# A change to a kernel

A Trainium2 kernel in raw Bass. Each change is traced through the code before it is run; then its result is given, and at the end why.

## The inputs

From the reference program:

~~~python
D_MODEL = 1024
BATCH = 1
SEQ = 256
DEPTH = 2
SSM_WIDTH = D_MODEL // 2
SSM_GROUP = 16
SSM_GROUPS = SSM_WIDTH // SSM_GROUP
SSM_STATE = 64
ATTN_WIDTH = D_MODEL - SSM_WIDTH
ATTN_HEAD_DIM = 64
ATTN_HEADS = ATTN_WIDTH // (2 * ATTN_HEAD_DIM)
IN_COLS = SSM_WIDTH + 3 * ATTN_WIDTH
D_FF = 2752
N_EXPERTS = 8
TOP_K = 2
D_FF_EXPERT = 3584
N_DENSE = (DEPTH + 1) // 2
N_MOE = DEPTH // 2
Q_BLOCK = 128
NORM_EPS = 1e-6
STEP_MIN = 1e-3
STEP_MAX = 1e-1
kernel_name = "hymba_style_s5_diffattn_moe_encoder"
~~~

The reference program's inputs, by name, type and shape:

~~~text
x: float32 [1, 256, 1024]
g_mix: float32 [2, 1024]
w_in: float32 [2, 1024, 2048]
ssm_lambda_re: float32 [2, 2, 32, 64]
ssm_lambda_im: float32 [2, 2, 32, 64]
ssm_log_step: float32 [2, 2, 32]
ssm_b_re: float32 [2, 2, 32, 64, 16]
ssm_b_im: float32 [2, 2, 32, 64, 16]
ssm_c_re: float32 [2, 2, 32, 16, 64]
ssm_c_im: float32 [2, 2, 32, 16, 64]
ssm_d: float32 [2, 512]
w_glu: float32 [2, 512, 512]
b_glu: float32 [2, 512]
g_ssm_out: float32 [2, 512]
lambda_q1: float32 [2, 64]
lambda_k1: float32 [2, 64]
lambda_q2: float32 [2, 64]
lambda_k2: float32 [2, 64]
g_subln: float32 [2, 128]
w_out: float32 [2, 1024, 1024]
g_ffn: float32 [2, 1024]
dense_w_gate: float32 [1, 1024, 2752]
dense_w_up: float32 [1, 1024, 2752]
dense_w_down: float32 [1, 2752, 1024]
w_router: float32 [1, 1024, 8]
b_router: float32 [1, 8]
moe_w_gate: float32 [1, 8, 1024, 3584]
moe_w_up: float32 [1, 8, 1024, 3584]
moe_w_down: float32 [1, 8, 3584, 1024]
g_final: float32 [1024]
~~~

## The kernel

This version passes the check below. Parts that the changes do not touch are left out, as marked.

~~~python
import math
from contextlib import ExitStack
import numpy as np
import concourse.bass as bass
from concourse import mybir
ALU = mybir.AluOpType
ACT = mybir.ActivationFunctionType
F32 = mybir.dt.float32
F32R = mybir.dt.float32r
I32 = mybir.dt.int32
AX = mybir.AxisListType
P = 128
D = 1024
KT = D // P
SEQ = 256
TT = SEQ // P
DEPTH = 2
SW = 512
FT = SW // P
GROUP, STATE = 16, 64
NG = SW // GROUP
GP = NG // 2
ST = GP * 2
HEADS, HD = 4, 64
DFF, DFF_E, NE = 2752, 3584, 8
HC = 2 * P
NC_D = -(-DFF // HC)
NC_E = DFF_E // HC
PIECE = 4 * 2 * HC
RING = 6
AHEAD = 4
SKIP = 3
CAP = P
EPS = 1e-6
ROUND = 1.5 * 2.0 ** 23
INV2PI = 1.0 / (2.0 * math.pi)
TWOPI = 6.283185
GELU_C = math.sqrt(2.0 / math.pi)
LINIT = [0.8 - 0.6 * math.exp(-0.3 * i) for i in range(DEPTH)]
SLOPES = [2.0 ** (-8.0 * (h + 1) / HEADS) for h in range(HEADS)]
C_ID, C_ONE, C_TRI, C_DIST, C_T, C_SLOT, C_E8 = 0, 128, 256, 384, 896, 1152, 1280
C_N = 1296
Q_GMIX, Q_GFFN, Q_D, Q_BGLU, Q_GSSM, Q_GSUB, Q_LRE, Q_LIM, Q_LS, Q_LQ, Q_BR = 0, 8, 16, 20, 24, 28, 29, 61, 93, 125, 381
Q_N = Q_BR + NE
ZQKV_AT = (0, 1, 2, 4, 6, 8)
HEAD_AT = [9 + 4 * h for h in range(HEADS)]
ATN_AT = [HEAD_AT[2 * b + 1] + 6 for b in range(HEADS // 2)]
T_EXP, T_PROBS, T_TURN, T_OUT = 2, 3, 4, 5
def beside(i):
    work = []
    for h in range(HEADS):
        at = i - HEAD_AT[h]
        if at == 0:
            work += [(f"map{h}.{m}", "D") for m in range(2)]
        elif at == T_TURN:
            work.append((f"turn{h}", "A"))
        elif at == T_OUT:
            work.append((f"head{h}", "A"))
    for b, first in enumerate(ATN_AT):
        if i == first:
            work.append((f"oms{b}", "A"))
        if first <= i < first + 4:
            n = 2 * (i - first)
            work += [(f"atn{2 * b + k // 4}.{k % 4}", "D") for k in (n, n + 1)]
    return work
UNITS = ([("norm", "D"), ("norm", "A")] * 2 + [("zu", "A")] * 2 + [("zqkv", "A")] * 6
         + [w for i in range(ST) for w in beside(i)] + [("glu", "A")] * 2 + [("out", "D")] * 4 + [("fnorm", "D"), ("fnorm", "A")] * 2)
UL = len(UNITS)
FIRST = {}
for _i, (_s, _) in enumerate(UNITS):
    FIRST.setdefault(_s, _i)
RING0, RINGN = 4, 4
SCATTER = (4, 5, 7, 4)
def unit(l, stage, k=0):
    return l * UL + FIRST[stage] + k
def emptied(u):
    who = UNITS[u % UL][1]
    return who, (u // UL) * sum(w == who for _, w in UNITS) + sum(w == who for _, w in UNITS[:u % UL + 1])
def added_here(i):
    return i <= ZQKV_AT[-1]
N_ADDED = sum(added_here(i) for i in range(ST))
def bank(u):
    return RING0 + u % RINGN
def pieces_before(m):
    return 3 * NC_D + 3 * NC_E * m
def encoder(nc, x, consts, rows, params, bmat, cmat, wmix, wglu, wrouter, wffn, out):
    with ExitStack() as ctx:
        scope = [ctx]
        def sb(name, shape, dt=F32):
            return scope[0].enter_context(nc.sbuf_tensor(name, shape, dt))
        def sem(name):
            return ctx.enter_context(nc.semaphore(name))
        ps = ctx.enter_context(nc.psum_tensor("ps", [P, 8, 512], F32))
        X = sb("X", [P, TT, D])
        hn = sb("hn", [P, TT, D])
        hT = sb("hT", [P, KT, SEQ])
        raw = sb("raw", [P, RING, PIECE])
        cst = sb("cst", [P, C_N])
        par = sb("par", [P, DEPTH, Q_N])
        wr = sb("wr", [P, KT, NE])
        rt = sb("rt", [P, 8, TT, NE])
        cnt = sb("cnt", [1, NE], I32)
        col = sb("col", [P, 96])
        scope[0] = ExitStack()
        wh = sb("wh", [P, RING, PIECE], F32R)
        wl = sb("wl", [P, RING, PIECE], F32R)
        xh = sb("xh", [P, KT, SEQ], F32R)
        xl = sb("xl", [P, KT, SEQ], F32R)
        hidh = sb("hidh", [P, 2, SEQ], F32R)
        hidl = sb("hidl", [P, 2, SEQ], F32R)
        hv = sb("hv", [P, 2, HC])
        pick = sb("pick", [P, 2, TT, CAP])
        wT = sb("wT", [P, SEQ])
        ybuf = sb("ybuf", [P, D])
        scope[0].close()
        scope[0] = ctx
        mixw = sb("mixw", [P, 2, KT, 512])
        bw = sb("bw", [P, FT, 2, 2, P])
        small = sb("small", [P, 16, ST])
        cw = sb("cw", [P, 2, ST, 32])
        work = sb("work", [P, 33 * SEQ])
        def part(at, *shape):
            names = "abcd"[:len(shape)]
            sizes = dict(zip(names, shape))
            flat = work[:, at * SEQ:at * SEQ + math.prod(shape) * SEQ]
            return flat.rearrange(f"p ({' '.join(names)} t) -> p {' '.join(names)} t", **sizes)
        phase = part(0, 2)
        turns = part(2, 2, 2)
        trig = part(6, 3, 3)
        ri1 = part(15, 2)
        ri2 = part(17, 2)
        st = part(19, 3, 2)
        ro = part(25, 2, 2, 2)
        S = hn[:, 0].rearrange("p (m q t) -> p m q t", m=2, q=TT)
        A = hn[:, 1].rearrange("p (h q t) -> p h q t", h=2, q=TT)
        AT = hT[:, 0:4].rearrange("p (h k) t -> p h k t", h=2)
        osq = hT[:, 4:8].rearrange("p (k a) t -> p k a t", k=2)
        uT = sb("uT", [P, FT, SEQ])
        qk = sb("qk", [P, 2, HEADS, SEQ])
        qT, kT = qk[:, 0], qk[:, 1]
        wg = qk[:].rearrange("p a (f b) t -> p (a f) (b t)", b=2)
        v = sb("v", [P, TT, 512])
        cat = sb("cat", [P, KT, SEQ])
        yt = sb("yt", [P, FT, SEQ])
        yq = sb("yq", [P, FT, SEQ])
        th = sb("th", [P, FT, SEQ])
        craw = cat[:].rearrange("p (r a) (b n) -> p r (a b) n", r=2, n=32)
        ctmp = yt[:].rearrange("p a (b n) -> p (a b) n", n=32)
        ident = cst[:, C_ID:C_ID + P]
        ones = cst[:, C_ONE:C_ONE + P]
        names = """in_x in_cst in_par in_b in_c in_glu in_wr out_done unit_done emptied_act emptied_dve act_chain
            dve_chain sumsq rstd hn_ready small_act small_dve cw_ready phase_ready frac_ready trig_ready bu_ready
            bu_read ri_ready scanned summed c_done y_read gin gtanh g_ready gss_done gss_root qs_ready
            score_ready exp_done att_ready cat_ready hi_done lo_done piece_done xh_done xl_done silu_done
            hv_ready turned hid_hi hid_lo dense_added lg_done routed_exp ex_done picked weighed gathered wt_done
            wt_ready acc_act acc_dve scattered added mixer_done gain_in sel_ready pos_done tables_ready xh_ready
            final_ready products""".split()
        s = {n: sem(n) for n in names}
        mix_full = [sem(f"mix_full{i}") for i in range(2)]
        raw_full = [sem(f"raw_full{i}") for i in range(RING)]
        block = ctx.enter_context(nc.Block())
        def chunk(l, k):
            return 6 * l + k
        def last_use(c):
            stage, k = [("zu", 1), ("zqkv", 1), ("zqkv", 3), ("zqkv", 5)][c % 6]
            return unit(c // 6, stage, k)
        def mix_wait(eng, c):
            eng.wait_ge(mix_full[c % 2], 16 * (c // 2 + 1))
        class Stack:
            def __init__(self, m):
                self.moe, self.n = m is not None, NC_D if m is None else NC_E
                self.shift = 0 if self.moe else SKIP
                self.m = 0 if m is None else m
                self.q0, self.c0, self.k0 = (3 * NC_D, NC_D, (3 * NC_D + SKIP) // RING) if self.moe else (0, 0, 0)
            def slot(self, j):
                return (j + self.shift) % RING
            def piece(self, j, g):
                return self.m * (3 * NC_E) + g * RING + (self.q0 + j)
            def chunk(self, c, g):
                return self.m * NC_E + g * 2 + (self.c0 + c)
            def loads(self, j, g):
                turns = self.m * (3 * NC_E // RING) + g + (self.k0 + (j + self.shift) // RING)
                return turns * 16 + (0 if self.slot(j) < SKIP else 16)
# ... lines 184 to 199 left out
        def at_least(eng, what, n):
            if not isinstance(n, int) or n > 0:
                eng.wait_ge(s[what], n)
        @block.sync
        def _(sp):
            sp.dma_start(X[:], x).then_inc(s["in_x"], 16)
            sp.dma_start(par[:], params).then_inc(s["in_par"], 16)
            sp.dma_start(cst[:], consts).then_inc(s["in_cst"], 16)
            def mix(l, k):
                c = chunk(l, k)
                if k >= 2:
                    sp.wait_ge(s["unit_done"], last_use(c - 2) + 1)
                sp.dma_start(mixw[:, c % 2], wmix[l, k]).then_inc(mix_full[c % 2], 16)
            def glu(l):
                sp.wait_ge(s["unit_done"], unit(l, f"map{HEADS - 1}.1") + 1)
                sp.dma_start(wg, wglu[l]).then_inc(s["in_glu"], 16)
            def load(slot, index, free):
                if free is not None:
                    sp.wait_ge(s["lo_done"], free)
                src = wffn[index] if isinstance(index, int) else wffn[bass.ds(index, 1)].rearrange("a p n -> p (a n)")
                sp.dma_start(raw[:, slot], src).then_inc(raw_full[slot], 16)
            mix(0, 0)
            mix(0, 1)
# ... lines 223 to 246 left out
            with sp.Fori(0, NE) as e:
                c = sp.value_load(cnt[0:1, bass.ds(e, 1)], min_val=0, max_val=SEQ)
                with sp.If(c > CAP):
                    n = sp.snap(m, min_val=NE, max_val=2 * NE)
                    with sp.Fori(0, 3 * NC_E // RING) as g:
                        for j in range(RING):
                            load(j, 3 * NC_E * e + RING * g + (base + j),
                                 3 * NC_E * n + RING * g + (base + j - RING + 1))
                    sp.reg_add(m, m, 1)
            for t in range(TT):
                sp.wait_ge(s["final_ready"], t + 1)
                sp.dma_start(out[:, t], hn[:, t]).then_inc(s["out_done"], 16)
            sp.wait_ge(s["out_done"], 16 * TT)
        @block.gpsimd
        def _(pool):
            for l in range(DEPTH):
                if l:
                    pool.wait_ge(s["piece_done"], 3 * NC_D)
                pool.dma_start(bw[:], bmat[l]).then_inc(s["in_b"], 16)
                pool.dma_start(craw[:], cmat[l]).then_inc(s["in_c"], 16)
                for i in range(ST):
                    n = ST * l + i
                    b = i % 2
                    pool.wait_ge(s["scanned"], n + 1)
                    if n >= 2:
                        pool.wait_ge(s["c_done"], n - 1)
                    nc.gpsimd.tensor_tensor(ro[:, b, 0], st[:, n % 3], trig[:, n % 3, 0:1, :].to_broadcast([P, 2, SEQ]),
                                            ALU.mult)
                    nc.gpsimd.tensor_tensor(ro[:, b, 1], st[:, n % 3, ::-1, :], trig[:, n % 3, 2:0:-1, :],
                                            ALU.mult).then_inc(s["products"], 1)
                    if added_here(i):
                        pool.wait_ge(s["products"], n + 1)
                        nc.gpsimd.tensor_tensor(ro[:, b, 0], ro[:, b, 0], ro[:, b, 1],
                                                ALU.add).then_inc(s["summed"], 1)
            pool.wait_ge(s["mixer_done"], 1)
            pool.dma_start(ybuf[:], rows[:, 0:D]).then_inc(s["gain_in"], 16)
            pool.wait_ge(s["xh_ready"], 1)
            pool.dma_start(ybuf[:], rows[:, D:2 * D]).then_inc(s["gain_in"], 16)
        @block.scalar
        def _(act):
            chain = [0]
            def link(ins):
                chain[0] += 1
                ins.then_inc(s["act_chain"], 1)
                act.wait_ge(s["act_chain"], chain[0])
            def full(u):
                act.wait_ge(s["unit_done"], u + 1)
            def norm_squares(m, tokens_ready=None):
                for t in range(TT):
                    if tokens_ready:
                        tokens_ready(t)
                    ins = nc.scalar.activation(hn[:, t], X[:, t], ACT.Square, accum_out=col[:, 2 * t:2 * t + 1])
                ins.then_inc(s["sumsq"], 1)
                act.wait_ge(s["rstd"], 2 * m + 1)
                nc.scalar.activation(col[:, 8:10], col[:, 4:6], ACT.Sqrt).then_inc(s["small_act"], 1)
            def norm_empty(l, stage, gain):
                for k in (1, 3):
                    full(unit(l, stage, k))
                    for j in range(2):
                        f = 2 * k + j
                        ins = nc.scalar.activation(hT[:, f, :], ps[:, bank(unit(l, stage, k)), j * 256:j * 256 + 256],
                                                   ACT.Copy, scale=par[:, l, gain + f:gain + f + 1])
                    ins.then_inc(s["emptied_act"], 1)
            def phases(l, i):
                n = ST * l + i
                act.wait_ge(s["small_dve"], 4 * l + 4)
                if n:
                    act.wait_ge(s["frac_ready"], n)
                nc.scalar.activation(phase[:, 0], cst[:, C_T:C_T + SEQ], ACT.Copy, scale=small[:, 4, i:i + 1])
                chain[0] += 1
                nc.scalar.activation(phase[:, 1], cst[:, C_T:C_T + SEQ], ACT.Identity, bias=col[:, 17:18],
                                     scale=small[:, 4, i:i + 1]).then_inc(s["act_chain"], 1)
            def nearest(l, i):
                act.wait_ge(s["act_chain"], chain[0])
                if ST * l + i >= 2:
                    act.wait_ge(s["trig_ready"], ST * l + i - 1)
                nc.scalar.activation(turns[:, i % 2], phase[:], ACT.Copy, bias=ROUND).then_inc(s["phase_ready"], 1)
            def trigs(l, i, between=None):
                n = ST * l + i
                act.wait_ge(s["frac_ready"], n + 1)
                if n >= 3:
                    act.wait_ge(s["products"], n - 2)
                nc.scalar.activation(trig[:, n % 3, 0], turns[:, i % 2, 1], ACT.Sin, scale=-TWOPI)
                if between:
                    between()
                nc.scalar.activation(trig[:, n % 3, 1], turns[:, i % 2, 0], ACT.Sin, scale=-TWOPI)
                nc.scalar.activation(trig[:, n % 3, 2], turns[:, i % 2, 0], ACT.Sin,
                                     scale=TWOPI).then_inc(s["trig_ready"], 1)
            def gelu_tanh(l, ft):
                act.wait_ge(s["gin"], FT * l + ft + 1)
                nc.scalar.activation(th[:, ft], th[:, ft], ACT.Tanh, scale=GELU_C).then_inc(s["gtanh"], 1)
            def attention(l, h, at):
                if at == T_EXP:
                    for m in range(2):
                        act.wait_ge(s["score_ready"], 2 * (HEADS * l + h) + m + 1)
                        for q in range(TT):
                            c = 4 * (h % 2) + 2 * m + q
                            ins = nc.scalar.activation(S[:, m, q], S[:, m, q], ACT.Exp, bias=col[:, 64 + c:65 + c],
                                                       accum_out=col[:, 72 + c:73 + c])
                    ins.then_inc(s["exp_done"], 1)
                elif at == T_TURN:
                    u = unit(l, f"turn{h}")
                    full(u)
                    nc.scalar.activation(AT[:, h % 2], ps[:, bank(u)].rearrange("p (k t) -> p k t", k=TT),
                                         ACT.Copy).then_inc(s["emptied_act"], 1)
                elif at == T_OUT:
                    u = unit(l, f"head{h}")
                    full(u)
                    nc.scalar.activation(cat[:, FT + h], ps[:, bank(u), 0:SEQ], ACT.Copy, scale=col[:, 15:16])
                    nc.scalar.activation(osq[:, h // 2, h % 2], ps[:, bank(u), 0:SEQ],
                                         ACT.Square).then_inc(s["emptied_act"], 1)
            def upper(stack, j, g):
                q, slot = stack.piece(j, g), stack.slot(j)
                act.wait_ge(raw_full[slot], stack.loads(j, g))
                at_least(act, "piece_done", q - (RING - 1))
                nc.scalar.activation(wh[:, slot], raw[:, slot], ACT.Copy).then_inc(s["hi_done"], 1)
            def stream(stack, nt, more, middle=None):
                w = nt * P
                def hidden_upper(c, g):
                    act.wait_ge(s["turned"], stack.chunk(c, g) + 1)
                    nc.scalar.activation(hidh[:, :, 0:w], ps[:, 6, 0:2 * w].rearrange("p (a t) -> p a t", a=2),
                                         ACT.Copy).then_inc(s["hid_hi"], 1)
# ... lines 369 to 462 left out
            def gather(m):
                act.wait_ge(s["gathered"], m + 1)
                nc.scalar.activation(xh[:, :, 0:CAP], ps[:, 4:6].rearrange("p b (a t) -> p (b a) t", a=4),
                                     ACT.Copy).then_inc(s["xh_done"], 1)
            def expert(m, more):
                stack = Stack(m)
                def middle():
                    act.wait_ge(s["wt_done"], m + 1)
                    nc.scalar.activation(wT[:], ps[:, 7, 0:SEQ], ACT.Copy).then_inc(s["wt_ready"], 1)
                    if more:
                        gather(m + 1)
                stream(stack, 1, more, middle)
                act.wait_ge(s["piece_done"], stack.piece(3 * NC_E, 0))
                nc.scalar.activation(ybuf[:, 0:512], ps[:, 2], ACT.Copy).then_inc(s["acc_act"], 1)
# ... lines 477 to 496 left out
        def _(dve):
            chain = [0]
            def link(ins):
                chain[0] += 1
                ins.then_inc(s["dve_chain"], 1)
                dve.wait_ge(s["dve_chain"], chain[0])
            def full(u):
                dve.wait_ge(s["unit_done"], u + 1)
# ... lines 505 to 509 left out
            def small_act():
                small_acts[0] += 1
                dve.wait_ge(s["small_act"], small_acts[0])
# ... lines 513 to 526 left out
            def norm_empty(l, stage, gain):
                for k in (0, 2):
                    u = unit(l, stage, k)
                    full(u)
                    for j in range(2):
                        f = 2 * k + j
                        ins = ts(hT[:, f, :], ps[:, bank(u), j * 256:j * 256 + 256],
                                 par[:, l, gain + f:gain + f + 1], None, ALU.mult)
                    ins.then_inc(s["emptied_dve"], 1)
            def wrap(dst, src, tmp):
                link(ts(tmp, src, ROUND, None, ALU.add))
                link(stt(dst, tmp, ROUND, src, ALU.subtract, ALU.subtract))
# ... lines 539 to 577 left out
            def fold_c(l):
                sm = small
                def b(r):
                    return sm[:, r, :].rearrange("p (t a) -> p t a", a=1).to_broadcast([P, ST, 32])
# ... lines 582 to 587 left out
                link(tt(ctmp[:], craw[:, 1], b(14), ALU.mult))
                tt(cw[:, 1], cw[:, 1], ctmp[:], ALU.subtract).then_inc(s["cw_ready"], 1)
            def fracs(l, i):
                n = ST * l + i
                dve.wait_ge(s["phase_ready"], n + 1)
                stt(turns[:, i % 2], turns[:, i % 2], ROUND, phase[:], ALU.subtract,
                        ALU.subtract).then_inc(s["frac_ready"], 1)
            def gelu_in(l, ft):
                dve.wait_ge(s["c_done"], ST * l + 8 * (ft + 1))
                y = yt[:, ft]
                stt(y, uT[:, ft], par[:, l, Q_D + ft:Q_D + ft + 1], ps[:, 2 + ft % 2, 0:SEQ],
                    ALU.mult, ALU.add).then_inc(s["y_read"], 1)
                dve.wait_ge(s["y_read"], FT * l + ft + 1)
                link(tt(th[:, ft], y, y, ALU.mult))
                link(ts(th[:, ft], th[:, ft], 0.044715, 1.0, ALU.mult, ALU.add))
                tt(th[:, ft], th[:, ft], y, ALU.mult).then_inc(s["gin"], 1)
            def gelu_out(l, ft):
                dve.wait_ge(s["gtanh"], FT * l + ft + 1)
                stt(yq[:, ft], th[:, ft], 1.0, yt[:, ft], ALU.add, ALU.mult).then_inc(s["g_ready"], 1)
            def rotate_in(l, i):
                n = ST * l + i
                b = i % 2
                dve.wait_ge(s["trig_ready"], n + 1)
                dve.wait_ge(s["bu_ready"], n + 1)
                if n:
                    dve.wait_ge(s["scanned"], n)
                bu = ps[:, b].rearrange("p (r t) -> p r t", r=2)
                tt(ri1[:], bu, trig[:, n % 3, 0:1, :].to_broadcast([P, 2, SEQ]), ALU.mult)
                tt(ri2[:], bu[:, ::-1, :], trig[:, n % 3, 1:3, :], ALU.mult).then_inc(s["bu_read"], 1)
            def add_in(l, i):
                dve.wait_ge(s["bu_read"], ST * l + i + 1)
                tt(ri1[:], ri1[:], ri2[:], ALU.add).then_inc(s["ri_ready"], 1)
            def scan(l, i):
                n = ST * l + i
                dve.wait_ge(s["ri_ready"], n + 1)
                if n >= 3:
                    dve.wait_ge(s["products"], n - 2)
                decay = small[:, 3, i:i + 1].to_broadcast([P, SEQ])
                for r in range(2):
                    ins = nc.vector.tensor_tensor_scan(st[:, n % 3, r], decay, ri1[:, r], 0.0, ALU.mult, ALU.add)
                ins.then_inc(s["scanned"], 1)
# ... lines 629 to 667 left out
            def lower(stack, j, g):
                dve.wait_ge(s["hi_done"], stack.piece(j, g) + 1)
                slot = stack.slot(j)
                tt(wl[:, slot], raw[:, slot], wh[:, slot].bitcast(F32), ALU.subtract).then_inc(s["lo_done"], 1)
            def stream(stack, nt, more, early=None, middle=None):
                w = nt * P
                def hidden_lower(c, g):
                    dve.wait_ge(s["hid_hi"], stack.chunk(c, g) + 1)
                    tt(hidl[:, :, 0:w], ps[:, 6, 0:2 * w].rearrange("p (a t) -> p a t", a=2),
                       hidh[:, :, 0:w].bitcast(F32), ALU.subtract).then_inc(s["hid_lo"], 1)
# ... lines 678 to 763 left out
            dve.wait_ge(s["gain_in"], 16)
            full(unit(DEPTH - 1, "fnorm", 3))
            for t in range(TT):
                link(tt(hn[:, t], hn[:, t], ybuf[:], ALU.mult))
            dve.wait_ge(s["lg_done"], 1)
            e8 = cst[:, C_E8:C_E8 + 16].rearrange("p (a e) -> p a e", a=TT)
            lg, oh0, oh1, tmp, sel, gate = (rt[:, j] for j in range(6))
            def wide(c):
                return col[:, c:c + TT].rearrange("p (a b) -> p a b", b=1).to_broadcast([P, TT, NE])
            def largest(val, onehot):
                link(nc.vector.reduce_max(col[:, val:val + TT], lg, axis=AX.X))
                link(tt(tmp, lg, wide(val), ALU.is_equal))
                link(tt(tmp, tmp, e8, ALU.mult))
                link(nc.vector.tensor_reduce(col[:, 48:50], tmp, axis=AX.X, op=ALU.min))
                link(tt(onehot, e8, wide(48), ALU.is_equal))
# ... lines 779 to 784 left out
            tt(col[:, 40:42], col[:, 52:54], col[:, 50:52], ALU.subtract).then_inc(s["routed_exp"], 1)
            tt(sel, oh0, oh1, ALU.add).then_inc(s["sel_ready"], 1)
            dve.wait_ge(s["ex_done"], 1)
            link(ts(col[:, 42:44], col[:, 44:46], 1.0, None, ALU.add))
            link(nc.vector.reciprocal(col[:, 54:56], col[:, 42:44]))
            link(tt(col[:, 56:58], col[:, 44:46], col[:, 54:56], ALU.mult))
            link(tt(gate, oh0, wide(54), ALU.mult))
            link(tt(tmp, oh1, wide(56), ALU.mult))
            link(tt(gate, gate, tmp, ALU.add))
            dve.wait_ge(s["pos_done"], 1)
            pos = ps[:, 5, 0:TT * NE].rearrange("p (a e) -> p a e", a=TT)
            link(ts(rt[:, 6], pos, 1.0, None, ALU.add))
            link(tt(rt[:, 6], rt[:, 6], sel, ALU.mult))
            link(ts(rt[:, 7], rt[:, 6], -1.0 - CAP, None, ALU.add))
            link(ts(rt[:, 6], rt[:, 6], -1.0, None, ALU.add))
            nc.vector.tensor_copy(cnt[:], ps[0:1, 5, TT * NE:TT * NE + NE]).then_inc(s["tables_ready"], 1)
            dve.wait_ge(s["tables_ready"], 1)
            def find(m, e, part, weighted):
                slot = cst[:, C_SLOT:C_SLOT + CAP]
                e = slice(e, e + 1) if isinstance(e, int) else bass.ds(e, 1)
                at_least(dve, "wt_done" if weighted else "gathered", m)
                for t in range(TT):
                    if weighted:
                        ins = ts(pick[:, 1, t], slot, rt[:, 6 + part, t, e], rt[:, 5, t, e], ALU.is_equal, ALU.mult)
                    else:
                        ins = ts(pick[:, 0, t], slot, rt[:, 6 + part, t, e], None, ALU.is_equal)
                ins.then_inc(s["weighed" if weighted else "picked"], 1)
            def gather(m):
                dve.wait_ge(s["xh_done"], m + 2)
                tt(xl[:, :, 0:CAP], ps[:, 4:6].rearrange("p b (a t) -> p (b a) t", a=4),
                   xh[:, :, 0:CAP].bitcast(F32), ALU.subtract).then_inc(s["xl_done"], 1)
            def add(m):
                for k in range(2 * TT):
                    dve.wait_ge(s["scattered"], 2 * TT * m + (k + 1))
                    xs = X[:, k // 2, (k % 2) * 512:(k % 2) * 512 + 512]
                    tt(xs, xs, ps[:, SCATTER[k]], ALU.add).then_inc(s["added"], 1)
            def expert(m, e, part, prev, more):
                def early():
                    if prev:
                        add(m - 1)
                    find(m, e, part, True)
                    if more:
                        find(m + 1, e + 1, 0, False)
                stack = Stack(m)
                stream(stack, 1, more, early, (lambda: gather(m + 1)) if more else None)
                dve.wait_ge(s["piece_done"], stack.piece(3 * NC_E, 0))
                nc.vector.tensor_copy(ybuf[:, 512:D], ps[:, 3]).then_inc(s["acc_dve"], 1)
# ... lines 832 to 842 left out
            with dve.Fori(0, NE) as e:
                c = dve.value_load(cnt[0:1, bass.ds(e, 1)], min_val=0, max_val=SEQ)
                with dve.If(c > CAP):
                    n = dve.snap(m, min_val=NE, max_val=2 * NE)
                    for j in range(AHEAD):
# ... lines 848 to 853 left out
            nc.vector.memset(col[:, 60:61], 0.0).then_inc(s["xh_ready"], 1)
            norm_scale(2 * DEPTH, "final_ready", ybuf)
        @block.tensor
        def _(pe):
            mm = nc.tensor.matmul
            def free(u):
                if u >= RINGN:
                    who, n = emptied(u - RINGN)
                    pe.wait_ge(s["emptied_act" if who == "A" else "emptied_dve"], n)
            def empty_wait(u):
                who, n = emptied(u)
                pe.wait_ge(s["emptied_act" if who == "A" else "emptied_dve"], n)
# ... lines 866 to 874 left out
                                                      hn[:, t, f * P:(f + 1) * P], ident)
                    ins.then_inc(s["unit_done"], 1)
            def ht_ready(l, stage):
                empty_wait(unit(l, stage, 2))
                empty_wait(unit(l, stage, 3))
            def project(l, u, c, k):
                free(u)
                for j in range(2):
                    n = 2 * k + j
                    for f in range(KT):
                        ins = mm(ps[:, bank(u), j * 256:j * 256 + 256], mixw[:, c % 2, f, n * P:(n + 1) * P],
                                 hT[:, f, :], start=(f == 0), stop=(f == KT - 1))
                ins.then_inc(s["unit_done"], 1)
                return ins
            def bu(l, i):
                n = ST * l + i
                if n >= 2:
                    pe.wait_ge(s["bu_read"], n - 1)
                gp, d = i // 2, i % 2
                ft, q = gp // 4, 32 * (gp % 4)
                u = uT[q:q + 32, ft, ::-1] if d else uT[q:q + 32, ft, :]
                for r in range(2):
                    ins = mm(ps[:, i % 2, r * 256:r * 256 + 256], bw[q:q + 32, ft, d, r, :], u, start=True, stop=True,
                             tile_position=(q, 0))
                ins.then_inc(s["bu_ready"], 1)
            def outputs(l, i):
                n = ST * l + i
                gp, d = i // 2, i % 2
                ft, q = gp // 4, 32 * (gp % 4)
                if i % 8 == 0 and FT * l + ft >= 2:
                    pe.wait_ge(s["y_read"], FT * l + ft - 1)
                if added_here(i):
                    pe.wait_ge(s["summed"], N_ADDED * l + i + 1)
                else:
                    pe.wait_ge(s["products"], n + 1)
                addends = 1 if added_here(i) else 2
                for k in range(addends):
                    for r in range(2):
                        a = ro[:, i % 2, k, r, ::-1] if d else ro[:, i % 2, k, r, :]
                        ins = mm(ps[q:q + 32, 2 + ft % 2, 0:SEQ], cw[:, r, i, :], a,
                                 start=(d == 0 and k == 0 and r == 0),
                                 stop=(d == 1 and k == addends - 1 and r == 1), tile_position=(0, q))
                ins.then_inc(s["c_done"], 1)
            def attention(l, stage):
                u, h = unit(l, stage), int(stage.split(".")[0][-1])
                free(u)
                if stage[:3] == "map":
                    m = int(stage[-1])
                    if h == 0:
                        empty_wait(unit(l, "zqkv", 5))
                    r = slice(HD * m, HD * m + HD)
                    for q in range(TT):
                        ins = mm(ps[:, bank(u), q * 256:q * 256 + 256], qT[r, h, q * P:(q + 1) * P], kT[r, h, :],
                                 start=True, stop=True)
                elif stage[:4] == "turn":
                    pe.wait_ge(s["att_ready"], HEADS * l + h + 1)
                    for kt in range(TT):
                        for q in range(TT):
                            ins = nc.tensor.transpose(ps[:, bank(u), kt * 256 + q * P:kt * 256 + (q + 1) * P],
                                                      A[:, h % 2, q, kt * P:(kt + 1) * P], ident)
                elif stage[:4] == "head":
                    empty_wait(unit(l, f"turn{h}"))
                    for kt in range(TT):
                        ins = mm(ps[:, bank(u), 0:SEQ], v[:, kt, h * P:(h + 1) * P], AT[:, h % 2, kt],
                                 start=(kt == 0), stop=(kt == TT - 1))
                elif stage[:3] == "oms":
                    empty_wait(unit(l, f"head{2 * h + 1}"))
                    for a in range(2):
                        for t in range(TT):
                            c = TT * a + t
                            ins = mm(ps[:, bank(u), c:c + 1], osq[:, h, a, t * P:(t + 1) * P], ones[:, 0:1],
                                     start=True, stop=True)
                else:
                    k = int(stage[-1])
                    c, t = chunk(l, 4 + k % 2), k // 2
                    if h == 0 and k < 2:
                        mix_wait(pe, c)
                    ins = mm(ps[:, bank(u), :], cat[:, FT + h, t * P:(t + 1) * P], mixw[:, c % 2, FT + h, :],
                             start=True, stop=True)
                ins.then_inc(s["unit_done"], 1)
            def glu(l, k, fs):
                u = unit(l, "glu", k)
                if fs[0] == 0:
                    free(u)
                for f in fs:
                    for j in range(2):
                        n = 2 * k + j
                        ins = mm(ps[:, bank(u), j * 256:j * 256 + 256], wg[:, f, n * P:(n + 1) * P], yq[:, f],
                                 start=(f == 0 and j == 0), stop=(f == FT - 1 and j == 1))
                if fs[-1] == FT - 1:
                    ins.then_inc(s["unit_done"], 1)
            def output(l, k, fs):
                u = unit(l, "out", k)
                c, t = chunk(l, 4 + k % 2), k // 2
                if fs[0] == 0:
                    free(u)
                for f in fs:
                    ins = mm(ps[:, bank(u), :], cat[:, f, t * P:(t + 1) * P], mixw[:, c % 2, f, :],
                             start=(f == 0), stop=(f == FT - 1))
                if fs[-1] == FT - 1:
                    ins.then_inc(s["unit_done"], 1)
            def zqkv(l, k):
                u = unit(l, "zqkv", k)
                if k % 2 == 0:
                    mix_wait(pe, chunk(l, 1 + k // 2))
                if k < 4:
                    project(l, u, chunk(l, 1 + k // 2), k % 2)
                else:
                    free(u)
                    t = k - 4
                    for f in range(KT):
                        ins = mm(ps[:, bank(u), :], hT[:, f, t * P:(t + 1) * P], mixw[:, chunk(l, 3) % 2, f, :],
                                 start=(f == 0), stop=(f == KT - 1))
                    ins.then_inc(s["unit_done"], 1)
            def stream(stack, nt, after_b0=None, middle=None):
                halves = ((xh, wh), (xl, wh), (xh, wl))
                def turn(c, g):
                    pe.wait_ge(s["hv_ready"], stack.chunk(c, g) + 1)
                    for a in range(2):
                        for t in range(nt):
                            ins = nc.tensor.transpose(ps[:, 6, (a * nt + t) * P:(a * nt + t + 1) * P],
                                                      hv[:, t, a * P:(a + 1) * P], ident)
                    ins.then_inc(s["turned"], 1)
                def step(j, g, kind, c):
# ... lines 999 to 1004 left out
                    if kind == "D":
                        pe.wait_ge(s["hid_lo"], k + 1)
                        first, last = j == 4 and isinstance(g, int) and g == 0, j == 3 * stack.n - 1
                        for a in range(2):
                            for t in range(nt):
                                for i, (x2, w2) in enumerate(((hidh, wh), (hidl, wh), (hidh, wl))):
                                    for n in range(2):
                                        at = a * D + n * 512
                                        ins = mm(ps[:, 2 + 2 * t + n], x2[:, a, t * P:(t + 1) * P],
                                                 w2[:, slot, at:at + 512], start=first and a == 0 and i == 0, stop=last and a == 1 and i == 2)
                        ins.then_inc(s["piece_done"], 1)
                        return
                    if kind == "A":
                        at_least(pe, "hv_ready", k if nt == TT else k - 1)
                    for t in range(nt):
                        b = t if nt == TT else c % 2
                        for f in range(4):
                            fx = f + (4 if kind == "B" else 0)
                            for i, (x2, w2) in enumerate(halves):
                                ins = mm(ps[:, b], x2[:, fx, t * P:(t + 1) * P], w2[:, slot, f * 512:(f + 1) * 512],
                                         start=(fx == 0 and i == 0), stop=(fx == KT - 1 and i == 2))
                    ins.then_inc(s["piece_done"], 1)
                    if kind == "A" and c:
                        turn(c - 1, g)
                    if j == 1 and after_b0:
                        after_b0()
                stack.walk(pe, step)
            for l in range(DEPTH):
                if l == 0:
                    pe.wait_ge(s["in_cst"], 16)
                norm(l, "norm", 2 * l)
                ht_ready(l, "norm")
                mix_wait(pe, chunk(l, 0))
                for k in range(2):
                    project(l, unit(l, "zu", k), chunk(l, 0), k)
                empty_wait(unit(l, "zu", 1))
                pe.wait_ge(s["in_b"], 16 * (l + 1))
                bu(l, 0)
                for i in range(ST):
                    if i + 1 < ST:
                        bu(l, i + 1)
                    if i in ZQKV_AT:
                        zqkv(l, ZQKV_AT.index(i))
                    for stage, _ in beside(i):
                        attention(l, stage)
                    if i == 1:
                        pe.wait_ge(s["cw_ready"], l + 1)
                    if i:
                        outputs(l, i - 1)
                pe.wait_ge(s["in_glu"], 16 * (l + 1))
                pe.wait_ge(s["g_ready"], FT * (l + 1) - 1)
                glu(l, 0, range(FT - 1))
                outputs(l, ST - 1)
                glu(l, 1, range(FT - 1))
                pe.wait_ge(s["g_ready"], FT * (l + 1))
                for k in range(2):
                    glu(l, k, range(FT - 1, FT))
                pe.wait_ge(s["cat_ready"], 2 * l + 1)
                for k in range(4):
                    output(l, k, range(FT // 2))
                pe.wait_ge(s["qs_ready"], l + 1)
                for t in range(TT):
                    for f in range(FT):
                        ins = mm(ps[:, 2, t:t + 1], th[:, f, t * P:(t + 1) * P], ones[:, 0:1], start=(f == 0),
                                 stop=(f == FT - 1))
                ins.then_inc(s["gss_done"], 1)
                for k in range(4):
                    output(l, k, range(FT // 2, FT))
                norm(l, "fnorm", 2 * l + 1)
                ht_ready(l, "fnorm")
                if l == 0:
# ... lines 1076 to 1078 left out
            for t in range(TT):
                for f in range(KT):
                    ins = mm(ps[:, 4, t * NE:(t + 1) * NE], hT[:, f, t * P:(t + 1) * P], wr[:, f, :],
                             start=(f == 0), stop=(f == KT - 1))
            ins.then_inc(s["lg_done"], 1)
            pe.wait_ge(s["sel_ready"], 1)
            tri = cst[:, C_TRI:C_TRI + P]
            mm(ps[:, 5, 0:NE], tri, rt[:, 4, 0], start=True, stop=True)
            mm(ps[:, 5, NE:2 * NE], ones, rt[:, 4, 0], start=True, stop=False)
            mm(ps[:, 5, NE:2 * NE], tri, rt[:, 4, 1], start=False, stop=True)
            mm(ps[:, 5, 2 * NE:3 * NE], ones, rt[:, 4, 0], start=True, stop=False)
            mm(ps[:, 5, 2 * NE:3 * NE], ones, rt[:, 4, 1], start=False, stop=True).then_inc(s["pos_done"], 1)
            def gather(m, added):
                pe.wait_ge(s["picked"], m + 1)
                at_least(pe, "added", added)
                for f in range(KT):
                    for t in range(TT):
                        ins = mm(ps[:, 4 + f // 4, (f % 4) * P:(f % 4 + 1) * P], hn[:, t, f * P:(f + 1) * P],
                                 pick[:, 0, t], start=(t == 0), stop=(t == TT - 1))
                ins.then_inc(s["gathered"], 1)
            def scatter(m):
                pe.wait_ge(s["wt_ready"], m + 1)
                pe.wait_ge(s["acc_act"], m + 1)
                pe.wait_ge(s["acc_dve"], m + 1)
                for k in range(2 * TT):
                    if k == 3:
                        pe.wait_ge(s["added"], 2 * TT * m + 1)
                    t, n = k // 2, k % 2
                    mm(ps[:, SCATTER[k]], wT[:, t * P:(t + 1) * P], ybuf[:, n * 512:(n + 1) * 512],
                       start=True, stop=True).then_inc(s["scattered"], 1)
            def expert(m, prev, more):
                def middle():
                    pe.wait_ge(s["weighed"], m + 1)
                    if prev:
                        pe.wait_ge(s["added"], 2 * TT * m)
                    for t in range(TT):
                        ins = nc.tensor.transpose(ps[:, 7, t * P:(t + 1) * P], pick[:, 1, t], ident)
                    ins.then_inc(s["wt_done"], 1)
                    if more:
                        gather(m + 1, 2 * TT * m)
                pe.wait_ge(s["xl_done"], m + 2)
                stream(Stack(m), 1, (lambda: scatter(m - 1)) if prev else None, middle)
# ... lines 1121 to 1129 left out
            with pe.Fori(0, NE) as e:
                c = pe.value_load(cnt[0:1, bass.ds(e, 1)], min_val=0, max_val=SEQ)
                with pe.If(c > CAP):
                    n = pe.snap(m, min_val=NE, max_val=2 * NE)
                    pe.wait_ge(s["added"], 2 * TT * n)
                    gather(n, 2 * TT * n)
                    expert(n, False, False)
                    scatter(n)
                    pe.reg_add(m, m, 1)
def constants():
    c = np.zeros((P, C_N), np.float32)
    p = np.arange(P)
    c[:, C_ID:C_ID + P] = np.eye(P)
    c[:, C_ONE:C_ONE + P] = 1.0
    c[:, C_TRI:C_TRI + P] = p[:, None] < p[None, :]
    for q in range(TT):
        c[:, C_DIST + q * SEQ:C_DIST + (q + 1) * SEQ] = np.abs(p[:, None] + q * P - np.arange(SEQ)[None, :])
    c[:, C_T:C_T + SEQ] = np.arange(SEQ)
    c[:, C_SLOT:C_SLOT + P] = p
    c[:, C_E8:C_E8 + 16] = np.tile(np.arange(NE) - NE, 2)
    return c
def kernel(**inputs):
    import concourse.bacc as bacc
    from concourse.bass_utils import run_bass_kernel_spmd
    a = {k: np.asarray(v) for k, v in inputs.items()}
    f32 = np.float32
    def by_feature(g, n):
        return g.reshape(DEPTH, n, P).transpose(0, 2, 1)
    def by_state(g):
        return g.reshape(DEPTH, 2, GP, 2, STATE).transpose(0, 3, 4, 2, 1).reshape(DEPTH, P, ST)
    def on_all(r):
        return np.broadcast_to(r[:, None, :], (r.shape[0], P, r.shape[1]))
    step = np.broadcast_to(a["ssm_log_step"][..., None], a["ssm_lambda_re"].shape)
    par = np.concatenate([
        by_feature(a["g_mix"], KT), by_feature(a["g_ffn"], KT), by_feature(a["ssm_d"], FT),
        by_feature(a["b_glu"], FT), by_feature(a["g_ssm_out"], FT), by_feature(a["g_subln"], 1),
        by_state(a["ssm_lambda_re"]), by_state(a["ssm_lambda_im"]), by_state(step),
        on_all(np.concatenate([a["lambda_q1"], a["lambda_k1"], a["lambda_q2"], a["lambda_k2"]], 1)),
        on_all(np.broadcast_to(a["b_router"], (DEPTH, NE)))], 2)
    rows = on_all(np.concatenate([a["g_ffn"][1], a["g_final"]])[None])[0]
    bmat = np.zeros((DEPTH, 4, 2, GROUP, FT, 2, 2, 2, STATE), f32)
    cmat = np.zeros((DEPTH, 2, STATE, 2, FT, 4, 2, 2, GROUP), f32)
    for r, (b, c) in enumerate((("ssm_b_re", "ssm_c_re"), ("ssm_b_im", "ssm_c_im"))):
        b6 = a[b].reshape(DEPTH, 2, FT, 4, 2, STATE, GROUP)
        c6 = a[c].reshape(DEPTH, 2, FT, 4, 2, GROUP, STATE)
        for g in range(2):
            bmat[:, :, g, :, :, :, r, g, :] = b6[:, :, :, :, g].transpose(0, 3, 5, 2, 1, 4)
            cmat[:, g, :, r, :, :, :, g, :] = c6[:, :, :, :, g].transpose(0, 5, 2, 3, 1, 4)
    bmat = bmat.reshape(DEPTH, P, FT, 2, 2, P)
    cmat = cmat.reshape(DEPTH, P, 2, ST, 32)
    def chunks(w, kt, n):
        return w.reshape(DEPTH, kt, P, n, 512).transpose(0, 3, 2, 1, 4)
    wmix = np.concatenate([chunks(a["w_in"], KT, 4), chunks(a["w_out"], KT, 2)], 1)
    wglu = chunks(a["w_glu"], FT, 1)[:, 0]
    wrouter = a["w_router"][0].reshape(KT, P, NE).transpose(1, 0, 2)
    def ffn(gate, up, down, nch):
        n, _, dff = gate.shape
        pad = ((0, 0), (0, 0), (0, nch * HC - dff))
        gu = np.stack([np.pad(w, pad).reshape(n, 2, 4, P, nch, HC) for w in (gate, up)])
        gu = gu.transpose(1, 5, 2, 4, 3, 0, 6).reshape(n, nch, 2, P, PIECE)
        dn = np.pad(down, ((0, 0), pad[2], (0, 0))).reshape(n, nch, 2, P, D).transpose(0, 1, 3, 2, 4)
        dn = dn.reshape(n, nch, P, PIECE)
        out = [gu[:, 0, 0], gu[:, 0, 1]]
        for c in range(1, nch):
            out += [gu[:, c, 0], gu[:, c, 1], dn[:, c - 1]]
        out.append(dn[:, nch - 1])
        return np.stack(out, 1).reshape(n * 3 * nch, P, PIECE)
    wffn = np.concatenate([
        ffn(a["dense_w_gate"], a["dense_w_up"], a["dense_w_down"], NC_D),
        ffn(a["moe_w_gate"][0], a["moe_w_up"][0], a["moe_w_down"][0], NC_E)])
    arrays = {
        "x_in": a["x"][0].reshape(TT, P, D).transpose(1, 0, 2),
        "consts": constants(), "rows": rows, "params": par.transpose(1, 0, 2), "bmat": bmat, "cmat": cmat,
        "wmix": wmix, "wglu": wglu, "wrouter": wrouter, "wffn": wffn,
    }
    arrays = {k: np.ascontiguousarray(v, dtype=f32) for k, v in arrays.items()}
    nc = bacc.Bacc("TRN2", target_bir_lowering=False, num_devices=1)
    aps = [nc.dram_tensor(k, v.shape, F32, kind="ExternalInput").ap() for k, v in arrays.items()]
    out = nc.dram_tensor("y_out", (P, TT, D), F32, kind="ExternalOutput").ap()
    encoder(nc, *aps, out)
    got = run_bass_kernel_spmd(nc, [arrays], core_ids=[0]).results[0]["y_out"]
    return np.ascontiguousarray(got.transpose(1, 0, 2)).reshape(1, SEQ, D)
~~~

## The check

Each version is built for the chip and then run in the instruction-level simulator with its race detector on. The run must end, and the outputs must be finite and agree with the reference within bounds. A version can fail by a data race, a semaphore race, a deadlock, NaN or inf, wrong values, a read of memory that it has not written, or a refusal by the build. The simulator fills memory that was never written with NaN and refuses most reads of bytes that still belong to an earlier tile.

## Change 1, to the kernel above

~~~diff
--- before.py
+++ after.py
@@ -38,8 +38,8 @@
 GELU_C = math.sqrt(2.0 / math.pi)
 LINIT = [0.8 - 0.6 * math.exp(-0.3 * i) for i in range(DEPTH)]
 SLOPES = [2.0 ** (-8.0 * (h + 1) / HEADS) for h in range(HEADS)]
-C_ID, C_ONE, C_TRI, C_DIST, C_T, C_SLOT, C_E8 = 0, 128, 256, 384, 896, 1152, 1280
-C_N = 1296
+C_ID, C_ONE, C_TRI, C_DIST, C_T, C_E8 = 0, 128, 256, 384, 896, 1152
+C_N = 1168
 Q_GMIX, Q_GFFN, Q_D, Q_BGLU, Q_GSSM, Q_GSUB, Q_LRE, Q_LIM, Q_LS, Q_LQ, Q_BR = 0, 8, 16, 20, 24, 28, 29, 61, 93, 125, 381
 Q_N = Q_BR + NE
 ZQKV_AT = (0, 1, 2, 4, 6, 8)
@@ -79,6 +79,8 @@
 def added_here(i):
     return i <= ZQKV_AT[-1]
 N_ADDED = sum(added_here(i) for i in range(ST))
+def place(i):
+    return i // 8, (i % 8) // 4, 32 * (i % 4)
 def bank(u):
     return RING0 + u % RINGN
 def pieces_before(m):
@@ -118,7 +120,7 @@
         bw = sb("bw", [P, FT, 2, 2, P])
         small = sb("small", [P, 16, ST])
         cw = sb("cw", [P, 2, ST, 32])
-        work = sb("work", [P, 33 * SEQ])
+        work = sb("work", [P, 41 * SEQ])
         def part(at, *shape):
             names = "abcd"[:len(shape)]
             sizes = dict(zip(names, shape))
@@ -130,7 +132,7 @@
         ri1 = part(15, 2)
         ri2 = part(17, 2)
         st = part(19, 3, 2)
-        ro = part(25, 2, 2, 2)
+        ro = part(25, 4, 2, 2)
         S = hn[:, 0].rearrange("p (m q t) -> p m q t", m=2, q=TT)
         A = hn[:, 1].rearrange("p (h q t) -> p h q t", h=2, q=TT)
         AT = hT[:, 0:4].rearrange("p (h k) t -> p h k t", h=2)
@@ -266,10 +268,10 @@
                 pool.dma_start(craw[:], cmat[l]).then_inc(s["in_c"], 16)
                 for i in range(ST):
                     n = ST * l + i
-                    b = i % 2
+                    b = i % 4
                     pool.wait_ge(s["scanned"], n + 1)
-                    if n >= 2:
-                        pool.wait_ge(s["c_done"], n - 1)
+                    if n >= 4:
+                        pool.wait_ge(s["c_done"], n - 3)
                     nc.gpsimd.tensor_tensor(ro[:, b, 0], st[:, n % 3], trig[:, n % 3, 0:1, :].to_broadcast([P, 2, SEQ]),
                                             ALU.mult)
                     nc.gpsimd.tensor_tensor(ro[:, b, 1], st[:, n % 3, ::-1, :], trig[:, n % 3, 2:0:-1, :],
@@ -800,7 +802,7 @@
             nc.vector.tensor_copy(cnt[:], ps[0:1, 5, TT * NE:TT * NE + NE]).then_inc(s["tables_ready"], 1)
             dve.wait_ge(s["tables_ready"], 1)
             def find(m, e, part, weighted):
-                slot = cst[:, C_SLOT:C_SLOT + CAP]
+                slot = cst[:, C_T:C_T + CAP]
                 e = slice(e, e + 1) if isinstance(e, int) else bass.ds(e, 1)
                 at_least(dve, "wt_done" if weighted else "gathered", m)
                 for t in range(TT):
@@ -890,8 +892,7 @@
                 n = ST * l + i
                 if n >= 2:
                     pe.wait_ge(s["bu_read"], n - 1)
-                gp, d = i // 2, i % 2
-                ft, q = gp // 4, 32 * (gp % 4)
+                ft, d, q = place(i)
                 u = uT[q:q + 32, ft, ::-1] if d else uT[q:q + 32, ft, :]
                 for r in range(2):
                     ins = mm(ps[:, i % 2, r * 256:r * 256 + 256], bw[q:q + 32, ft, d, r, :], u, start=True, stop=True,
@@ -899,22 +900,24 @@
                 ins.then_inc(s["bu_ready"], 1)
             def outputs(l, i):
                 n = ST * l + i
-                gp, d = i // 2, i % 2
-                ft, q = gp // 4, 32 * (gp % 4)
+                ft, d, _ = place(i)
                 if i % 8 == 0 and FT * l + ft >= 2:
                     pe.wait_ge(s["y_read"], FT * l + ft - 1)
-                if added_here(i):
-                    pe.wait_ge(s["summed"], N_ADDED * l + i + 1)
-                else:
-                    pe.wait_ge(s["products"], n + 1)
-                addends = 1 if added_here(i) else 2
-                for k in range(addends):
+                added = [added_here(i), added_here(i + 1)]
+                pe.wait_ge(s["products"], n + 2)
+                if any(added):
+                    pe.wait_ge(s["summed"], N_ADDED * l + i + sum(added))
+                for k in range(2):
                     for r in range(2):
-                        a = ro[:, i % 2, k, r, ::-1] if d else ro[:, i % 2, k, r, :]
-                        ins = mm(ps[q:q + 32, 2 + ft % 2, 0:SEQ], cw[:, r, i, :], a,
-                                 start=(d == 0 and k == 0 and r == 0),
-                                 stop=(d == 1 and k == addends - 1 and r == 1), tile_position=(0, q))
-                ins.then_inc(s["c_done"], 1)
+                        for j in range(2):
+                            if k and added[j]:
+                                continue
+                            _, _, q = place(i + j)
+                            a = ro[:, (i + j) % 4, k, r, ::-1] if d else ro[:, (i + j) % 4, k, r, :]
+                            ins = mm(ps[q:q + 32, 2 + ft % 2, 0:SEQ], cw[:, r, i + j, :], a,
+                                     start=(d == 0 and k == 0 and r == 0),
+                                     stop=(d == 1 and k == 1 - added[j] and r == 1), tile_position=(0, q))
+                ins.then_inc(s["c_done"], 2)
             def attention(l, stage):
                 u, h = unit(l, stage), int(stage.split(".")[0][-1])
                 free(u)
@@ -1047,14 +1050,14 @@
                         zqkv(l, ZQKV_AT.index(i))
                     for stage, _ in beside(i):
                         attention(l, stage)
-                    if i == 1:
+                    if i == 2:
                         pe.wait_ge(s["cw_ready"], l + 1)
-                    if i:
-                        outputs(l, i - 1)
+                    if i and i % 2 == 0:
+                        outputs(l, i - 2)
                 pe.wait_ge(s["in_glu"], 16 * (l + 1))
                 pe.wait_ge(s["g_ready"], FT * (l + 1) - 1)
                 glu(l, 0, range(FT - 1))
-                outputs(l, ST - 1)
+                outputs(l, ST - 2)
                 glu(l, 1, range(FT - 1))
                 pe.wait_ge(s["g_ready"], FT * (l + 1))
                 for k in range(2):
@@ -1145,7 +1148,6 @@
     for q in range(TT):
         c[:, C_DIST + q * SEQ:C_DIST + (q + 1) * SEQ] = np.abs(p[:, None] + q * P - np.arange(SEQ)[None, :])
     c[:, C_T:C_T + SEQ] = np.arange(SEQ)
-    c[:, C_SLOT:C_SLOT + P] = p
     c[:, C_E8:C_E8 + 16] = np.tile(np.arange(NE) - NE, 2)
     return c
 def kernel(**inputs):
@@ -1156,7 +1158,7 @@
     def by_feature(g, n):
         return g.reshape(DEPTH, n, P).transpose(0, 2, 1)
     def by_state(g):
-        return g.reshape(DEPTH, 2, GP, 2, STATE).transpose(0, 3, 4, 2, 1).reshape(DEPTH, P, ST)
+        return g.reshape(DEPTH, 2, GP, 2, STATE).reshape(DEPTH, 2, FT, 4, 2, STATE).transpose(0, 4, 5, 2, 1, 3).reshape(DEPTH, P, ST)
     def on_all(r):
         return np.broadcast_to(r[:, None, :], (r.shape[0], P, r.shape[1]))
     step = np.broadcast_to(a["ssm_log_step"][..., None], a["ssm_lambda_re"].shape)
@@ -1168,13 +1170,13 @@
         on_all(np.broadcast_to(a["b_router"], (DEPTH, NE)))], 2)
     rows = on_all(np.concatenate([a["g_ffn"][1], a["g_final"]])[None])[0]
     bmat = np.zeros((DEPTH, 4, 2, GROUP, FT, 2, 2, 2, STATE), f32)
-    cmat = np.zeros((DEPTH, 2, STATE, 2, FT, 4, 2, 2, GROUP), f32)
+    cmat = np.zeros((DEPTH, 2, STATE, 2, FT, 2, 4, 2, GROUP), f32)
     for r, (b, c) in enumerate((("ssm_b_re", "ssm_c_re"), ("ssm_b_im", "ssm_c_im"))):
         b6 = a[b].reshape(DEPTH, 2, FT, 4, 2, STATE, GROUP)
         c6 = a[c].reshape(DEPTH, 2, FT, 4, 2, GROUP, STATE)
         for g in range(2):
             bmat[:, :, g, :, :, :, r, g, :] = b6[:, :, :, :, g].transpose(0, 3, 5, 2, 1, 4)
-            cmat[:, g, :, r, :, :, :, g, :] = c6[:, :, :, :, g].transpose(0, 5, 2, 3, 1, 4)
+            cmat[:, g, :, r, :, :, :, g, :] = c6[:, :, :, :, g].transpose(0, 5, 2, 1, 3, 4)
     bmat = bmat.reshape(DEPTH, P, FT, 2, 2, P)
     cmat = cmat.reshape(DEPTH, P, 2, ST, 32)
     def chunks(w, kt, n):
~~~

### Trace

1. The hunks, in order.
 - `C_SLOT` is removed, `C_E8` moves to 1152, and `C_N` becomes 1168.
 - `place(i)` returns `i // 8, (i % 8) // 4, 32 * (i % 4)`.
 - `work` grows from 33 to 41 rows of `SEQ`, and `ro` has four slots.
 - Pool uses `b = i % 4` and waits `c_done` at `n - 3` from n = 4.
 - `find` reads `C_T` columns instead of `C_SLOT`.
 - `bu` and `outputs` index through `place`. `outputs` handles two steps and adds 2 to `c_done`.
 - PE calls `outputs(l, i - 2)` at even i, with the `cw_ready` wait at i = 2, and `outputs(l, ST - 2)` after the loop.
 - The host drops the slot row and reorders `by_state` and `cmat`.

2. Constants. `p` was written along the free axis, giving columns 0..127 on every partition. The first 128 columns of `C_T` hold `np.arange(SEQ)`, so 0..127 as well. `C_E8` occupies 1152..1167, which ends at `C_N`. `cst` and `consts` both take their width from `C_N`, so the values match.

3. Does the larger `work` fit? Bytes per partition:
 - Fixed: X, hn, hT 24576; raw 49152; cst 4672; par 3112; wr 256; rt 512; cnt 32; col 384. Sum 82696.
 - Mixer: mixw 32768; bw 8192; small 2048; cw 8192; work 41984; uT 4096; qk 8192; v 4096; cat 8192; yt, yq, th 12288. Sum 130048.
 - Total 212744. The Trainium skill's SBUF page gives about 208 KiB usable, which is 212992 bytes. That leaves 248.
 - Rounding par to 3136 and cnt to 64 adds 56 bytes at most. The total still fits, narrowly; the slot row's 512 bytes would not have.

4. The closed scope puts the FFN buffers over the mixer buffers, so the growth moves aliases. Offsets from the scope base:
 - FFN: wh 0, wl 49152, xh 98304, xl 106496, hidh 114688, hidl 116736, hv 118784, pick 120832, wT 122880, ybuf 123904 to 128000.
 - Mixer now: work 51200, uT 93184, qk 97280, v 105472, cat 109568, yt 117760, yq 121856, th 125952 to 130048.
 - Formerly th ended at 121856, so ybuf had no alias. Now it lies over yq and th.

5. Can a transfer reach these bytes too early? `craw` is in cat, now over xl, hidh and hidl. In layer 1 Pool first executes `pool.wait_ge(s["piece_done"], 3 * NC_D)`. That count includes every dense down piece, the last PE reads of hid, so the load comes after them.

6. The `ybuf` load is the sharper alias. Pool executes `pool.wait_ge(s["mixer_done"], 1)` after both layers' loops. If that count were reached in layer 0, the load could overwrite yq or th of layer 1. The increment is in left-out lines. The name and the threshold of 1, placed after both layers, point to one signal at the last mixer's end, but this remains a residual risk.
 On the PE side, `glu` reads yq and `gss_done` reads th before the final `output` halves, and the skill's TensorE page states that matmuls complete in program order. A signal after the out units are emptied therefore covers both reads.
 Dense-layer writers of hv follow the fnorm units, which PE issues after these reads. The new uT, qk and v positions are written after the layer-1 norm, behind the dense results.

7. Host order. `by_state` splits into depth, d, ft, q, g, state and transposes to depth, g, state, ft, d, q. Its column is 8·ft + 4·d + q, exactly `place`. For i = 0, 5, 31 this gives (0,0,0), (0,1,32), (3,1,96). `cmat` receives depth, state, FT, dir, 4, GROUP into axes FT,2,4, which is the same order. `bmat` keeps q as partition with ft, d, r in the free axis, and `bu` indexes it so. `small[:, 4, i:i+1]`, `small[:, 3, i:i+1]` and `cw[:, r, i + j, :]` use the new column consistently. The left-out parts of `fold_c` and `scalars` are unchanged.

8. `bu` row tiles. Consecutive steps now use different row tiles: i = 0 at q 0 in bank 0, i = 1 at q 32 in bank 1, i = 2 at q 64 in bank 0. Two row tiles of one tiling mode may not write one bank and quadrant at once. For i = 2, `pe.wait_ge(s["bu_read"], n - 1)` requires 1, which is VectorE's read of step 0. The collision is excluded by that wait.

9. `ro` slots. n = 4 rewrites slot 0 after `c_done` ≥ 1; the only increments take it to 2, after steps 0 and 1. n = 5 waits 2, n = 6 waits 3 and gets 4, n = 31 waits 28 from `outputs(26)`. In layer 1, n = 32 waits 29 and gets 32. Every overwrite follows its reads.

10. `outputs` readiness. Pair 0,1 waits `products` 2 and `summed` 2. Pair 8,9 has `added` = [True, False] and waits `products` 10, `summed` 9; with k = 1 only step 9 is emitted. Pair 10,11 needs `products` 12 and both addends. Layer 1's first pair waits `products` 34 and `summed` 11. All the counts match Pool's increments.

11. Accumulation. Forward steps 0..3 start the four quadrants and 4..7 stop them, so several groups stay open in one bank. The skill's PSUM page says that groups in different quadrants of a bank are independent. Each has one start, at d = 0, k = 0, r = 0; stops fall at k = 0 for added steps and k = 1 otherwise. The two interleaved column tiles touch disjoint quadrants. No partial sum is cleared.

12. Deadlock? PE at i = 2 waits `products` 2; Pool n = 0,1 needs no `c_done`. Pairing delays a `c_done` count by at most one step, while Pool's threshold fell by two. `gelu_in` needs 8, reached by `outputs(6)` at i = 8, as formerly. After the loop `g_ready` 3 needs `c_done` 24, given by `outputs(22)` at i = 24; steps 30 and 31 are not needed. `y_read` 1 for i = 16 depends only on the first tile. No cycle appears.

13. Is `ins.then_inc(s["c_done"], 2)` legal? The skill's overview gives compute increments as 1, without stating that a builder refuses another constant. All increments come from PE in order, and every wait is a threshold, so 0, 2, 4 is no semaphore race. Whether the value is accepted stays a modest build risk.

14. The forecast is a pass. The riskiest new access is Pool's `ybuf` load over yq and th, held by `pool.wait_ge(s["mixer_done"], 1)` with its increment unseen. The 248 spare bytes and the increment of 2 are the remaining doubts. No printed line shows a fault.

Verdict before the run: it passes the check (chance of passing: 77 in 100).

### Result

The version passed the check. It also gave the right result on a Trainium2 chip.

## Why change 1 passed

A near version was refused by the build:

~~~text
AssertionError: ran out of SBUF while allocating tensor th (dt.float32[128, 4, 256]); need 4096B, have 3648B (base=225696, top=229344)
  line 1212, in kernel: encoder(nc, *aps, out)
  line 148, in encoder: th = sb("th", [P, FT, SEQ])
  line 92, in sb: return scope[0].enter_context(nc.sbuf_tensor(name, shape, dt))
~~~

From that version to this one:

~~~diff
--- before.py
+++ after.py
@@ -39,6 +39,6 @@
 LINIT = [0.8 - 0.6 * math.exp(-0.3 * i) for i in range(DEPTH)]
 SLOPES = [2.0 ** (-8.0 * (h + 1) / HEADS) for h in range(HEADS)]
-C_ID, C_ONE, C_TRI, C_DIST, C_T, C_SLOT, C_E8 = 0, 128, 256, 384, 896, 1152, 1280
-C_N = 1296
+C_ID, C_ONE, C_TRI, C_DIST, C_T, C_E8 = 0, 128, 256, 384, 896, 1152
+C_N = 1168
 Q_GMIX, Q_GFFN, Q_D, Q_BGLU, Q_GSSM, Q_GSUB, Q_LRE, Q_LIM, Q_LS, Q_LQ, Q_BR = 0, 8, 16, 20, 24, 28, 29, 61, 93, 125, 381
 Q_N = Q_BR + NE
@@ -803,5 +803,5 @@
             dve.wait_ge(s["tables_ready"], 1)
             def find(m, e, part, weighted):
-                slot = cst[:, C_SLOT:C_SLOT + CAP]
+                slot = cst[:, C_T:C_T + CAP]
                 e = slice(e, e + 1) if isinstance(e, int) else bass.ds(e, 1)
                 at_least(dve, "wt_done" if weighted else "gathered", m)
@@ -1149,5 +1149,4 @@
         c[:, C_DIST + q * SEQ:C_DIST + (q + 1) * SEQ] = np.abs(p[:, None] + q * P - np.arange(SEQ)[None, :])
     c[:, C_T:C_T + SEQ] = np.arange(SEQ)
-    c[:, C_SLOT:C_SLOT + P] = p
     c[:, C_E8:C_E8 + 16] = np.tile(np.arange(NE) - NE, 2)
     return c
~~~

The easiest break was space. `work` grows from `33 * SEQ` to `41 * SEQ`, which adds 8 × 256 × 4 = 8192 bytes per partition for the four slots of `ro`, and `th` is the last tensor allocated.

The near version kept `C_SLOT` and `C_N = 1296`. Its message says `th` needs 4096B with 3648B left (229344 − 225696), so it was short by 448 bytes. Cutting `C_N` to 1168 takes 128 × 4 = 512 bytes off `cst`, allocated earlier. The base for `th` becomes 225184 and its end 229280, 64 bytes below the message's top of 229344.

The rule is the allocator's limit in the message; the skill's SBUF page gives about 208 KiB usable.

The saving is sound because `find` now reads `cst[:, C_T:C_T + CAP]`. `c[:, C_T:C_T + SEQ] = np.arange(SEQ)` puts 0..127 in those columns on every partition, the values `C_SLOT` held. `C_E8` at 1152 plus 16 ends at 1168.

The deeper `ro` is guarded by Pool's `pool.wait_ge(s["c_done"], n - 3)`: n = 4 reuses slot 0 only once `outputs(l, 0)` has raised the count to 2.

The trace in hindsight. The forecast was right; step 3 decided it, with step 2 showing that the values match.

Step 3 is false in "That leaves 248". The message's base exceeds 16384 plus the trace's sum (with the 512 restored, without `th`) by 152, and its top is 32 under 224 KiB: 248 − 152 − 32 = 64 spare. Step 14 repeats "248 spare bytes".



Steps 6 and 7 leaned on left-out lines, step 6 for the `mixer_done` increment and step 7 for `fold_c` and `scalars`. The pass settles the build's acceptance of the `c_done` increment of 2, and shows no fault from the aliases.

To carry over. When a change deepens a buffer in a nearly full SBUF, add up the bytes of every tensor allocated at the same time and leave room for allocator overhead that the shapes do not show. When a constant table is dropped to make space, check that the columns read instead hold the same values on every partition.
